# A change to a kernel

A Trainium2 kernel in raw Bass. Each change is traced through the code before it is run; then its result is given, and at the end why.

## The inputs

From the reference program:

~~~python
D_MODEL = 1024
BATCH = 1
SEQ = 512
DEPTH = 1
CTX_LEN = 256
GRID_W = 64
FOURIER_W = 512
FOURIER_GROUPS = 8
RWKV_W = D_MODEL - FOURIER_W
HEAD = 64
N_HEADS = RWKV_W // HEAD
N_DIR = 2
DECAY_RANK = 64
ICLR_RANK = 64
GATE_RANK = 128
D_FF = 2816
RWKV_PROJ_W = 3 * RWKV_W + N_DIR * DECAY_RANK + N_DIR * ICLR_RANK + GATE_RANK
PROJ_W = FOURIER_W + RWKV_PROJ_W
NORM_EPS = 1e-6
GN_EPS = 64e-5
KK_EPS = 1e-12
N_HEADS_2 = 8
HEAD_DIM = 64
D_ATT = N_HEADS_2 * HEAD_DIM
WIN_ROWS_MAX = 8
WIN_COLS = 16
D_CONV = 512
CONV_WIDTH = 31
N_GROUPS = 4
EXPERTS_PER_GROUP = 8
N_EXPERTS = N_GROUPS * EXPERTS_PER_GROUP
TOP_K_IN_GROUP = 2
D_EXPERT = 512
MOE_BLOCK = 128
NEG_INF = -1e30
Q0 = 0
K0 = Q0 + D_ATT
V0 = K0 + D_ATT
GLU0 = V0 + D_ATT
GA0 = GLU0 + 2 * D_CONV
GB0 = GA0 + D_MODEL
D_IN = GB0 + D_MODEL
_drawn_inputs = setup_inputs
def setup_inputs(seed=0):
    out = dict(first_inputs(seed))
    for name, value in second_inputs(seed + 1).items():
        if name != "x":
            out[name + "_2"] = value
    return out
def setup_inputs(seed=0):
    import zlib
    import numpy as np
    out = dict(_drawn_inputs(seed))
    spreads = {}
    factors = {'ctx': 3.136,
     'c_ctx': 5.579,
     'norm1_g': 2.714,
     'norm2_g': 3.098,
     'decay_w2': 8.0,
     'iclr_a2': 5.759,
     'k_k': 8.0,
     'k_a': 5.389,
     'gn_g': 8.0,
     'gn_b': 8.0,
     'fourier_g': 4.579,
     'ffn_conv_b': 6.745,
     'ctx_2': 3.907,
     'b_mod_2': 6.845,
     'norm_mix_2': 8.0,
     'rpb_2': 8.0,
     'conv_b_2': 8.0,
     'conv_ln_g_2': 8.0,
     'conv_ln_b_2': 8.0,
     'norm_ffn_2': 4.977,
     'b_router_group_2': 8.0,
     'b_router_expert_2': 8.0,
     'final_norm_2': 2.832}
    for name, (base, spread) in spreads.items():
        noise = np.random.default_rng([zlib.crc32(name.encode()), seed]).standard_normal(out[name].shape)
        drawn = base * np.exp(spread * noise) if base else spread * noise
        out[name] = jnp.asarray(drawn.astype(out[name].dtype))
    for name, factor in factors.items():
        out[name] = (out[name] * factor).astype(out[name].dtype)
    return out
~~~

## The kernel

This version passes the check below. Parts that the changes do not touch are left out, as marked.

~~~python
import numpy as np
import concourse.bass as bass
import concourse.mybir as mybir
from concourse.alu_op_type import AluOpType as ALU
ACT = mybir.ActivationFunctionType
F32 = mybir.dt.float32
I32 = mybir.dt.int32
U32 = mybir.dt.uint32
AX = mybir.AxisListType.X
ADD, SUB, MUL, MAX = ALU.add, ALU.subtract, ALU.mult, ALU.max
P = 128
D, KD = 1024, 8
SEQ, CTX = 512, 256
ALL = CTX + SEQ
GRID_W, ROWS = 64, SEQ // 64
CH, KC = 512, 4
HEAD = 64
CHUNK = 64
N_CTX, N_CHUNK = CTX // CHUNK, ALL // CHUNK
# ... lines 20 to 34 left out
BLOCK, SPAN = 16, 32
WINDOW, BIAS_OF = (0, 8, 24, 32), (0, 1, 1, 2)
def columns(fields):
    at, out = 0, {}
# ... lines 39 to 42 left out
FIELDS = [
# ... lines 44 to 46 left out
    ("b_mod", 48), ("norm_mix", 8), ("norm_ffn", 8),
    ("conv2_w", 31 * 4), ("conv2_b", 4), ("ln_g", 4), ("ln_b", 4), ("router_b", 36),
# ... lines 49 to 55 stand in the diff
def tiled(w, cols):
    k, m = w.shape
# ... lines 58 to 64 left out
def shape_constants():
    c = np.zeros((P, N_CONST), np.float32)
    p = np.arange(P)
    c[:, CAT["ident"]:][:, :128] = np.eye(P)
    c[:, CAT["ones"]:][:, :128] = 1
    c[:, CAT["head_ones"]:][:, :128] = p[:, None] // HEAD == p[None] // HEAD
# ... lines 71 to 79 stand in the diff
    c[:, CAT["upto"]:][:, :128] = (p[:, None] // CHUNK == p[None] // CHUNK) & (p[:, None] <= p[None])
    c[p, CAT["head_sum"] + 6 + p // HEAD] = 1
    for ct in range(4):
        c[:, CAT["head_spread"] + P * ct:][:, :P] = p[:, None] % 32 == 2 * ct + p[None] // HEAD
    c[:, CAT["before"]:][:, :128] = p[:, None] < p[None]
    for y in range(3):
        of, at = p[:, None] % BLOCK + (0, 16, 48)[y], np.arange(SPAN)[None] + (0, 8, 32)[y]
        start = np.clip(of - 8, 0, GRID_W - 16)
        c[:, CAT["window_neg"] + SPAN * y:][:, :SPAN] = np.where((at >= start) & (at < start + 16), 0, NEG)
    c[:, CAT["iota"]:][:, :P] = np.arange(P)[None]
    c[:, CAT["over_at"]:][:, :7] = SUBROWS * np.arange(1, 8)[None]
    c[:, CAT["turn_at"]:][:, :N_COLS + 1] = P * np.arange(N_COLS + 1)[None]
# ... lines 92 to 111 left out
def window_bias(rpb):
    q, row, col = np.arange(P)[:, None, None, None], np.arange(ROWS)[None, None, :, None], np.arange(SPAN)[None, None, None, :]
# ... lines 114 to 116 left out
def lay_out(i):
# ... lines 118 to 139 left out
    for name, a, b in (("cc1", "c", "c_ctx"), ("cc2", "c_2", "c_ctx_2")):
        both = np.stack([one[a][0], one[b]])
# ... lines 142 to 170 left out
class Core:
    def __init__(self, nc, d, out):
        self.nc, self.d, self.out = nc, d, out
        self.mem = nc.alloc_sbuf_tensor("mem", [P, 53100], F32)
        self.psum = nc.alloc_psum_tensor("psum", [P, 4096], F32)
        self.bank = [self.psum[:, 512 * i:512 * i + 512] for i in range(8)]
        self.vec = self.mem[:, 0:N_COL]
        self.const = self.mem[:, N_COL:N_COL + N_CONST]
        at = N_COL + N_CONST
# ... lines 180 to 189 left out
        self.free_at = at
# ... lines 191 to 208 left out
    def c(self, name, i=0, n=128):
        return self.const[:, CAT[name] + i:CAT[name] + i + n]
    def at(self, words, n):
        assert self.free_at + words + n <= 53100, (self.free_at + words + n)
        return self.mem[:, self.free_at + words:self.free_at + words + n]
# ... lines 214 to 229 left out
    def send_weights(self, sp, upto=None):
# ... lines 231 to 259 left out
        last = pe.matmul(bank[g:g + 32, :], k.c("pick", 31 - j // 4, 32), x, start=j < 4, stop=j >= len(pieces) - 4, skip_group_check=True)
# ... lines 261 to 263 left out
        last = pe.matmul(bank[:, at + 16 * q:at + 16 * q + 8], rows[:, P * q:P * q + P], k.c("by_piece", 0, 8),
                         start=True, stop=True, skip_group_check=True)
# ... lines 266 to 281 left out
class Applied:
    def __init__(self, k, name, src, dst, parts, gain, shift, after=None):
        self.src, self.dst, self.parts, self.gain, self.shift, self.after = src, dst, parts, gain, shift, after
        self.done = k.sem(name + "_applied")
    def apply(self, act):
        for kt in range(KD):
            if self.after:
                act.wait_ge(self.after, kt + 1)
            for i, (a, n) in enumerate(self.parts):
                act.activation(self.dst[:, kt, a:a + n], self.src[:, kt, a:a + n], ACT.Identity, bias=self.shift(kt, i),
                               scale=self.gain(kt, i)).then_inc(self.done, 1)
# ... lines 293 to 374 left out
            dve.tensor_scalar(mod[:, 8:16], mod[:, 8:16], 1.0, None, ADD).then_inc(s["scale"], 1)
# ... lines 376 to 382 left out
    def __init__(self, k, name, work, stat, spread, tiles=KD, second=None, stat2=None):
# ... lines 384 to 387 left out
        self.root, self.inverse = k.at(work + 1024 * n, P), k.at(work + 1024 * n + P, P)
# ... lines 389 to 394 left out
        ins = act.activation(halved(out) if len(src.shape) == 3 else out, src, ACT.Square)
# ... lines 396 to 400 left out
        for n, bank in enumerate((self.stat, self.stat2) if self.second else (self.stat,)):
# ... lines 402 to 503 left out
def factor_stage(k, A, R, K, B, r, kf, kk, vf, bonus_v, chunk_decay, wd, ad, lora, w0_rows, landed, store, r_dram, r_stored, temps):
    nc = k.nc
    W4 = ALL // 4
    ring = lambda at, n: k.mem[:, k.ring_at + at:k.ring_at + at + n]
    sig = ring(0, 6144).rearrange("p (t d c) -> p t d c", t=6, d=2)
    squares = ring(6144, 2 * ALL).rearrange("p (n w) -> p n w", n=2)
    root, inverse = ring(7680, W4), ring(7680 + W4, W4)
# ... lines 511 to 523 left out
    with nc.Block("factors") as block:
# ... lines 525 to 645 left out
        def _(dve):
            def bonus(ct):
                dve.wait_ge(s["bonus_mm"], 2 * ct + 2)
                dve.tensor_tensor(bonus_v[:, ct], k.bank[4 + ct][:, :], vf[:, ct, CTX:ALL], MUL).then_inc(s["bonus"], 1)
# ... lines 650 to 652 left out
            dve.memset(e_upto[0][:, :, 0], 1.0).then_inc(s["ones"], 1)
            dve.wait_ge(s["root"], 1)
            dve.reciprocal(inverse, root).then_inc(s["inverse"], 1)
            dve.memset(e_upto[1][:, :, 0], 1.0).then_inc(s["ones"], 1)
# ... lines 657 to 663 left out
            for u, (ct, d) in enumerate(units):
# ... lines 665 to 672 left out
                dve.wait_ge(s["scale"], u + 1)
# ... lines 674 to 685 left out
                dve.tensor_tensor(K[:, d, ct], t2, e_inv[u % 2], MUL).then_inc(s["k_done"], 1)
                dve.wait_ge(s["kk_a"], u + 1)
                dve.tensor_tensor(B[:, d, ct], B[:, d, ct], e_inv[u % 2], MUL).then_inc(s["b_done"], 1)
# ... lines 689 to 691 left out
def solve_blocks(eng, x, n, tmp, step, count):
    for j in range(31):
# ... lines 694 to 696 left out
        eng.tensor_tensor(part, x[:, 0:j + 1, j:j + 1].broadcast_to(shape),
                          n[:, j + 1:32, j:j + 1].rearrange("p i o -> p o i").broadcast_to(shape), MUL).then_inc(step, 1)
# ... lines 699 to 717 stand in the diff
    x_dram = nc.dram_tensor("scan_inverse", [N_CHUNK, 32, 1024], F32, kind="Internal").ap()
    batch = lambda x, b: x[4 * b:4 * b + 4].rearrange("n q c -> (n q) c")
    block = lambda x, c, h, b: x[c].rearrange("(q h b) (r c) -> h b r q c", h=2, b=2, r=32)[h, b]
    part = lambda h, b: slice(64 * h + 32 * b, 64 * h + 32 * b + 32)
# ... lines 722 to 729 stand in the diff
    over = lambda x, n=8: x.rearrange("p (q t) -> p q t", q=1).broadcast_to([x.shape[0], n, x.shape[1]])
    eye, eye_right = k.c("eye64", 0, 64), k.c("eye64", 32, 32)
    latent = lambda p: max(0, p - N_CTX)
    both = [(q, h) for q in range(8) for h in range(2)]
    piece = lambda x, q, h, p: x[heads[h], q // 4, q % 4, 64 * p:64 * p + 64]
    all_r = R.rearrange("p d c t -> p (d c t)")
    dft_tokens = all_r.rearrange("p (x t n) -> p x t n", x=2, t=4)
    dft_channels = ring(7680, 256)
# ... lines 738 to 743 stand in the diff
        @block_.sync
        def _(sp):
# ... lines 746 to 753 left out
            def inverse_out(b, src, step, n):
                sp.wait_ge(s[step], n)
                sp.dma_start(batch(x_dram, b), src).then_inc(s["x_out"], 16)
# ... lines 757 to 763 stand in the diff
                    for b in range(2):
                        sp.dma_start(X[part(h, b), c % 4, :, 32 * b:32 * b + 32], block(x_dram, c, h, b)).then_inc(s[f"x_in{c % 4}"], 16)
# ... lines 766 to 770 left out
            sp.wait_ge(s["v_mm"], 12)
# ... lines 772 to 775 left out
            sp.wait_ge(s["mixed"], KC)
            sp.dma_start(mixed_dram, before_y).then_inc(s["mixed_out"], 16)
            sp.wait_ge(s["tokens_mm"], KC)
            sp.dma_start(R, r_dram).then_inc(s["r_in"], 16)
# ... lines 780 to 784 left out
            for c in range(5, 8):
                inverse_in(c)
# ... lines 787 to 793 stand in the diff
            sp.wait_ge(s["loaded"], 16 * len(loads))
        @block_.gpsimd
        def _(pool):
            pool.memset(ring(4096, 2048), 0.0).then_inc(s["zeroed"], 1)
            pool.wait_ge(s["v_mm"], 12)
            pool.dma_start(dft_channels, k.d["chan_dft"]).then_inc(s["dft"], 16)
            pool.dma_start(before_y, uf_dram).then_inc(s["dft"], 16)
            pool.wait_ge(r_stored, 128)
            for x in range(2):
                pool.dma_start(all_r[:, 2048 * x:2048 * x + 2048], k.d["seq_dft"][x]).then_inc(s["tables"], 16)
            for b in (1, 2):
                if b == 1:
                    pool.wait_ge(s["v_mm"], 12)
                else:
                    pool.wait_ge(s["x_out"], 32)
                pool.memset(xb_p, 0.0).then_inc(s["zeroed"], 1)
                pool.wait_ge(s["zeroed"], b + 1)
# ... lines 811 to 814 left out
        def _(pe):
# ... lines 816 to 820 left out
            def columns_v(i):
                d, n = divmod(i, 6)
                bank = (G1, G2, G3, G4)[i % 4]
                if i >= 4:
                    pe.wait_ge(s[("v_even", "v_odd")[i % 2]], i // 2 - 1)
                if i == 6:
                    pe.wait_ge(s["vr"], 8)
                for c in range(2):
                    for ct in range(KC):
                        for h in range(2):
                            src = vf[:, ct] if d == 0 else vr[ct]
# ... lines 832 to 847 stand in the diff
                    pe.wait_ge(s["x"], p - 1 if p < 4 else p)
                for q, h in both:
# ... lines 850 to 864 stand in the diff
            def inverse(p, q, h, bank):
                last = pe.matmul(bank[heads[h], 256 + 32 * q:288 + 32 * q], TT[heads[h], q], E[heads[h], q], start=True, stop=True,
                                 skip_group_check=True)
                if (q, h) == both[-1]:
                    last.then_inc(s["q_mm"], 1)
            def whole_inverse(p, bank):
# ... lines 871 to 906 stand in the diff
                at = (3, 5)[ct % 2] * 512
                for t in range(4):
                    last = pe.matmul(k.psum[:, at + 256 * t:at + 256 * t + 256], uf[:, ct, P * t:P * t + P], dft_channels,
                                     start=True, stop=True, skip_group_check=True)
                last.then_inc(s["channels_mm"], 1)
            def tokens(ct):
                pe.wait_ge(s["channels"], ct + 1)
                pe.wait_ge(s["tables"], 32)
                if ct >= 2:
                    pe.wait_ge(s["mixed"], ct - 1)
# ... lines 917 to 919 left out
                last.then_inc(s["tokens_mm"], 1)
            first_banks = (GL, GU, GS, GY)
            for c in range(4):
                lower(c, first_banks[c])
            for i in range(12):
                columns_v(i)
                if i == 3:
                    for c in range(4, 8):
                        pe.wait_ge(s["n"], c - 3)
# ... lines 929 to 941 stand in the diff
            channels(2)
            tokens(1)
            channels(3)
            tokens(2)
            pe.wait_ge(s["mixed"], 2)
            corner(0, GL)
            tokens(3)
# ... lines 949 to 962 stand in the diff
            pe.wait_ge(s["n"], 10)
# ... lines 964 to 1011 stand in the diff
                if p == 0:
# ... lines 1013 to 1015 left out
                if p >= 2:
                    act.wait_ge(s["s_mm"], p - 1)
                if p >= N_CTX + 2:
                    act.wait_ge(s["y_mm"], latent(p) - 1)
                act.wait_ge(s["v_even"], 6)
                act.wait_ge(s["v_odd"], 6)
# ... lines 1022 to 1040 stand in the diff
            for i in range(0, 12, 2):
                act.wait_ge(s["v_mm"], i + 1)
                act.activation(columns_of_v(i), turned_v(i), ACT.Copy).then_inc(s["v_even"], 1)
            def take_channels(ct):
                act.wait_ge(s["channels_mm"], ct + 1)
                if ct >= 2:
                    act.wait_ge(s["tokens_mm"], ct - 1)
                at = (3, 5)[ct % 2] * 512
                act.activation(parts[ct % 2].rearrange("p t m -> p (t m)"), k.psum[:, at:at + 1024], ACT.Copy).then_inc(s["channels"], 1)
# ... lines 1050 to 1056 stand in the diff
            take_channels(2)
            take_mixed(1)
            take_channels(3)
            take_mixed(2)
# ... lines 1061 to 1078 stand in the diff
        def _(dve):
            def take_n(c, bank):
                dve.wait_ge(s["l_mm"], c + 1)
# ... lines 1082 to 1097 stand in the diff
            dve.memset(S, 0.0).then_inc(s["s"], 1)
            dve.tensor_copy(TT[:, :, 32:64], over(eye_right)).then_inc(s["tt"], 1)
            dve.memset(xb_d, 0.0).then_inc(s["s_sum"], 1)
            def take_v(i):
                dve.wait_ge(s["v_mm"], i + 1)
                dve.tensor_copy(columns_of_v(i), turned_v(i)).then_inc(s["v_odd"], 1)
# ... lines 1104 to 1110 left out
                take_v(i)
            dve.wait_ge(s["s_sum"], 1)
# ... lines 1113 to 1135 stand in the diff
                    dve.tensor_tensor(S, S, chunk_decay[:, p, :].rearrange("p (q t) -> p q t", t=1).broadcast_to([P, 8, 64]),
                                      MUL).then_inc(s["s"], 1)
                if p >= N_CTX:
                    dve.wait_ge(s["y_mm"], latent(p + 1))
                    if p == N_CTX:
                        dve.wait_ge(s["mixed_out"], 16)
                    for d in range(2):
                        c = p - N_CTX if d == 0 else N_CHUNK - 1 - p
                        y = Y[:, :, 64 * c:64 * c + 64]
                        new = GY[:, 256 * d:256 * d + 256].rearrange("p (c t) -> p c t", c=4)
                        new = new if d == 0 else new[:, :, ::-1]
# ... lines 1147 to 1156 stand in the diff
    squares = k.at(work + 2048, 4 * SEQ).rearrange("p (c t) -> p c t", c=4)
    root, inverse = k.at(work + 4096, P), k.at(work + 4096 + P, P)
    quarters = lambda x: x.rearrange("p (j w) -> p j w", j=4)
    s = {n: k.sem("rwkv_out_" + n) for n in ("mean_mm", "centred", "sq", "var_mm", "root", "inverse", "spread", "scaled", "based",
                                            "gate_mm", "done")}
    with nc.Block("rwkv_out") as block:
# ... lines 1163 to 1166 left out
        def _(pe):
            for ct in range(KC):
                pe.matmul(k.bank[ct][:, :], k.c("head_ones"), Y[:, ct], start=True, stop=True).then_inc(s["mean_mm"], 1)
# ... lines 1170 to 1182 left out
            pe.wait_ge(s["inverse"], 1)
# ... lines 1184 to 1190 left out
        def _(act):
# ... lines 1192 to 1199 left out
            act.activation(root, k.bank[0][:, 0:P], ACT.Sqrt, bias=k.v("eps_gn"), scale=1.0 / HEAD).then_inc(s["root"], 1)
# ... lines 1201 to 1203 left out
        def _(dve):
# ... lines 1205 to 1209 left out
            dve.reciprocal(inverse, root).then_inc(s["inverse"], 1)
# ... lines 1211 to 1224 left out
        self.banks, self.mod, self.rhs_ready, self.norm, self.before = [k.bank[b] for b in banks], mod, rhs_ready, norm, before
# ... lines 1226 to 1396 left out
        self.k, self.x, self.squares, self.bank = k, x, squares, bank
        self.root, self.inverse = k.at(work, 64), k.at(work + 64, 64)
# ... lines 1399 to 1428 left out
def ffn_stage(k, norm2, x1, gain, shift, h, hidden, work, down_args, mod_args, norm, context_args):
# ... lines 1430 to 1446 left out
    with nc.Block("ffn_up") as block:
# ... lines 1448 to 1513 left out
        def _(dve):
# ... lines 1515 to 1547 left out
            dve.tensor_scalar(total, norm.stat[:, 0:P], 1e-6 / D, 1e-12, MUL, ADD).then_inc(s["both"], 1)
            dve.wait_ge(s["both"], 1)
# ... lines 1550 to 1555 left out
def block_one(k):
# ... lines 1557 to 1568 left out
    rows, two = slice(0, P), [(d, slice(HEAD * d, HEAD * d + HEAD)) for d in range(2)]
# ... lines 1570 to 1578 left out
    vf, kf, r = three(22528, 4, ALL), three(35584, 4, ALL), three(38656, 4, SEQ)
# ... lines 1580 to 1587 left out
    A, R, K, B = four(0, ALL), four(6144, SEQ), four(10240, ALL), four(16384, ALL)
    bonus_v, Y, kk = three(25600, 4, SEQ), three(27648, 4, SEQ), three(25600, 4, ALL)
    chunk_decay = k.mem[:, k.decay_at:k.decay_at + 96].rearrange("p (n q) -> p n q", q=8)
    uf_dram = nc.dram_tensor("fourier_in", [P, 4 * SEQ], F32, kind="Internal").ap()
    r_dram = nc.dram_tensor("scan_r", [P, 2, KC, SEQ], F32, kind="Internal").ap()
    mixed_dram = nc.dram_tensor("fourier_out", [P, 4 * SEQ], F32, kind="Internal").ap()
    r_stored = k.sem("scan_r_stored")
    temps = (k.at(28672, 780), k.at(34048, 2 * ALL), k.at(31744, ALL), k.at(30208, ALL), k.at(40704, SEQ))
    factor_stage(k, A, R, K, B, r, kf, kk, vf, bonus_v, chunk_decay, wd, ad, lora, w0_rows, landed, (uf_dram, k.at(6144, 2048)), r_dram, r_stored, temps)
    context_of = lambda at: three(at, 8, ALL)[:, :, 0:CTX]
    x_low, x_high, mixed_at = context_of(0), context_of(10240), context_of(16384)
    x = lambda m: (x_low, x_high)[m // 4][:, 2 * (m % 4):2 * (m % 4) + 2]
    mixed = lambda ct: mixed_at[:, 2 * ct:2 * ct + 2]
# ... lines 1601 to 1607 stand in the diff
    rwkv_out_stage(k, Y, bonus_v, gd, g2, cat[:, 4:8], mixed, 30208, fourier_norm)
    x1, h2 = three(30208, KD, SEQ), three(35840, KD, SEQ)
    k.frees_later([k.number("w_out", g) for g in range(4)], "w_out_summed", 2)
    norm2, gains2 = Norm(k, "norm2", 22528, k.bank[4], k.bank[6]), k.small[:, 16:24]
    w_out_stage(k, cat, mixed, lambda m: m1[:, 16 + m, 0:1], x, x1, fourier_norm, norm2, gains2)
    hidden = three(0, KF, SEQ)
    x2 = three(17408, KD, SEQ)
    def down(m):
        out = []
        for half in range(2):
            g = k.number("w_down", 2 * m + half)
            w = k.slot(g, 11 * P).rearrange("p (k m) -> p k m", k=11)
            out.append((g, [(w[:, i], 11 * half + i) for i in range(11)]))
# ... lines 1621 to 1633 left out
        ins = pool.tensor_tensor(b, b, neg, ADD)
    ins.then_inc(done, 1)
def in_proj2_stage(k, x2, context, x, h, q, kf, v_tok, v_win, upad, sig, gate_a, gate_b, conv, bias0):
# ... lines 1637 to 1651 left out
    with nc.Block("in_proj2") as block:
        @block.sync
        def _(sp):
# ... lines 1655 to 1658 left out
            for b in range(4):
                for row in range(ROWS):
                    a, to = 64 * (row % 2) + WINDOW[b], SPAN * (row % 4)
# ... lines 1662 to 1695 left out
        def _(act):
            for kt in range(KD):
                act.wait_ge(s["normal"], kt + 1)
                act.activation(h[:, kt, CTX:ALL], h[:, kt, CTX:ALL], ACT.Identity, bias=shift[:, kt, 0:1],
                               scale=gain_f[:, kt:kt + 1]).then_inc(s["applied"], 1)
            for kt in range(KD):
                act.activation(h[:, kt, 0:CTX], context[:, kt], ACT.Identity, bias=shift[:, kt, 1:2],
                               scale=gain[:, kt, 1:2]).then_inc(s["applied"], 1)
            for i, (g, kind, t) in enumerate(units):
# ... lines 1705 to 1712 left out
                elif kind == "v":
                    half = g - k.number("w_in2_v", 0)
# ... lines 1715 to 1746 left out
def attention_stage(k, q, kf, v_ctx, v_win, att, biases, sums, work_p, work_t):
# ... lines 1748 to 1753 left out
    total, inverse = (sums[:, a:a + 16].rearrange("p (n u) -> p n u", n=2) for a in (8, 24))
    s = {n: k.sem("att_" + n) for n in ("masked", "s_mm", "biased", "neg", "exp", "turned", "pt", "av_mm", "inverse", "spread", "divisor", "out")}
    landed = [k.sem(f"att_bias_landed_{i}") for i in range(2)]
    heads = (slice(0, 64), slice(64, 128))
    scores_of = lambda u: k.psum[:, 1024 * (u % 2):1024 * (u % 2) + 1024].rearrange("p (h w) -> p h w", h=2)
    with nc.Block("attention") as block:
# ... lines 1760 to 1773 left out
        def _(pe):
            def scores(u):
# ... lines 1776 to 1778 left out
                for part in range(2):
                    for h in range(2):
                        r = heads[h]
                        keys = grid(kf[r, pair, CTX:ALL])[:, :, WINDOW[b]:WINDOW[b] + SPAN] if part == 0 else kf[r, pair, 0:CTX]
# ... lines 1783 to 1969 left out
def route_stage(k, x, spread, gain, shift, experts, h, weights, table, h_dram, w_router, work, at_rows, gather, gate, gate_row):
# ... lines 1971 to 1993 left out
    X, chosen = (spare[:, a:a + 256].rearrange("p (i a n) -> p i a n", i=2, a=4) for a in (3072, 3328))
# ... lines 1995 to 2007 left out
    with nc.Block("route") as block:
# ... lines 2009 to 2021 left out
        def _(pe):
# ... lines 2023 to 2029 left out
            for kt in range(KD):
                apply.ready(pe, kt, 0)
                half = slice(64 * (kt % 2), 64 * (kt % 2) + 64)
# ... lines 2033 to 2091 left out
            def over(x, n):
                return x.broadcast_to([P, 4, n])
# ... lines 2094 to 2140 left out
            step(dve.tensor_tensor_scan(upto, k.c("ones", 0, 33), chain, 0.0, MUL, ADD))
# ... lines 2142 to 2167 left out
                dve.tensor_scalar(diagonal[:, kt], k.c("ident"), gate(kt), None, MUL).then_inc(s["diagonal"], 1)
# ... lines 2169 to 2198 left out
        self.last = [k.sem(f"moe_last_landed_{i}") for i in range(2)]
# ... lines 2200 to 2263 left out
    def both_experts(pe, bank, name, n, xs, tiles, cols=slice(0, 512)):
        pair = [experts.weights(name, n, h) for h in range(2)]
# ... lines 2266 to 2291 left out
        for half in range(2):
# ... lines 2293 to 2298 left out
        pair = [experts.weights("w_downe", n, h)[0] for h in range(2)]
# ... lines 2300 to 2352 left out
            def over(o):
                n = N_TURN + o
                sp.wait_ge(down_mm, n)
                for h in range(2):
                    e = sp.value_load(k.over_i[0:1, 2 * o + h:2 * o + h + 1], min_val=0, max_val=N_EXP - 1)
                    for i, name in enumerate(("w_gate", "w_upe", "w_downe")):
                        experts.load(sp, name, e, 2 * i + h)
# ... lines 2360 to 2369 left out
            def over(o):
                gather(pool, N_TURN + o)
                scatter(pool, N_TURN + o)
                pool.wait_ge(stored[o % 2], 8 * N_TURN + 16 * (o // 2 + 1))
# ... lines 2374 to 2385 left out
            def over(o):
                n = N_TURN + o
                turn_x(pe, n)
                gate_up(pe, n)
                turn_hidden(pe, n)
                down(pe, n)
# ... lines 2392 to 2397 left out
            def over(o):
                act_part(act, N_TURN + o)
                act_silu(act, N_TURN + o)
# ... lines 2401 to 2409 left out
            def over(o):
                n = N_TURN + o
                dve_hidden(dve, n)
                dve_turned(dve, n)
                dve_rows(dve, n)
# ... lines 2415 to 2419 left out
    total, root, inverse = (k.small[:, a:a + 4] for a in (0, 4, 8))
    s = {n: k.sem("combine_" + n) for n in ("first", "both", "square", "root", "inverse", "out", "stored")}
    landed = [k.sem(f"combine_landed_{tt}") for tt in range(4)]
    eight = lambda x: x.rearrange("p (k n) -> p k n", k=KD)
# ... lines 2424 to 2449 left out
                dve.scalar_tensor_tensor(out=a, in0=b, scalar=weights[:, tt, 1:2], in1=a, op0=MUL, op1=ADD).then_inc(s["both"], 1)
# ... lines 2451 to 2544 left out
~~~

## The check

Each version is built for the chip and then run in the instruction-level simulator with its race detector on. The run must end, and the outputs must be finite and agree with the reference within bounds. A version can fail by a data race, a semaphore race, a deadlock, NaN or inf, wrong values, a read of memory that it has not written, or a refusal by the build. The simulator fills memory that was never written with NaN and refuses most reads of bytes that still belong to an earlier tile. The race detector takes semaphore waits and drains, with what follows from them, as order. Queue order serves between TensorE's matmuls and transposes, except in the row-tile case below; on another engine it does not order a compute instruction's write after an earlier compute instruction's read, whatever the distance. It also counts as data races, when nothing orders them, two engines on one PSUM bank and 32-partition quadrant, reads included; two matmuls from different row tiles of one tiling mode into one bank and quadrant; and two Pool instructions in which different Q7 cores both read or both write the same 16 partitions, the cores being counted from each operand's start partition. A wait on an engine's compute instruction covers its earlier compute instructions. Most reads of SBUF or PSUM bytes last written under another tensor's name are refused, padding included.

## Change 1, to the kernel above

~~~diff
--- before.py
+++ after.py
@@ -49,7 +49,7 @@
     ("eps_norm", 1), ("eps_gn", 1), ("eps_kk", 1), ("zero", 1), ("cc1", 16), ("cc2", 16),
 ]
 COL, N_COL = columns(FIELDS)
-CONSTS = [("ident", 128), ("ones", 128), ("head_ones", 128), ("eye64", 64), ("scan_l", 64), ("scan_f", 128), ("scan_r", 64), ("by_row", 2),
+CONSTS = [("ident", 128), ("ones", 128), ("head_ones", 128), ("eye64", 64), ("scan_l", 64), ("scan_a", 128), ("scan_r", 64), ("by_row", 2),
           ("upto", 128), ("head_sum", 38), ("head_spread", 4 * 128), ("before", 128), ("window_neg", 3 * 32),
           ("iota", 128), ("over_at", 7), ("turn_at", N_COLS + 1), ("slot_value", 16), ("pick", 63), ("by_piece", 8), ("quarter", 4 * 128)]
 CAT, N_CONST = columns(CONSTS)
@@ -71,9 +71,7 @@
     s, t = p[:, None] % CHUNK, np.arange(CHUNK)[None]
     c[:, CAT["eye64"]:][:, :64] = s == t
     c[:, CAT["scan_l"]:][:, :64] = -1.0 * (t < s)
-    c[:, CAT["scan_f"]:][:, :128] = 1
-    for h in range(2):
-        c[HEAD * h:HEAD * h + HEAD, CAT["scan_f"] + HEAD * h:][:, :HEAD] = (t < s)[:HEAD]
+    c[:, CAT["scan_a"]:][:, :128] = np.tile(t > s, 2)
     c[:, CAT["scan_r"]:][:, :64] = s <= t
     for t2 in range(2):
         c[t2::32, CAT["by_row"] + t2] = 1
@@ -699,19 +697,22 @@
         eng.wait_ge(step, count + 2 * j + 1)
         last = eng.tensor_tensor(x[:, 0:j + 1, j + 1:32], x[:, 0:j + 1, j + 1:32], part, ADD).then_inc(step, 1)
     return last
-def scan_stage(k, A, R, K, B, vf, Y, chunk_decay, work, after_v, before_y, r_dram, r_stored, uf_dram, mixed_dram, loads):
+def scan_stage(k, A, R, K, B, vf, Y, chunk_decay, work, after_v, before_y, r_at, r_dram, r_stored, uf_dram, mixed_dram, loads):
     nc = k.nc
     ring = lambda at, n: k.mem[:, k.ring_at + at:k.ring_at + at + n]
     pair = lambda x, n: x.rearrange("p (q c) -> p q c", q=n)
     blocks = lambda x: x.rearrange("p (r c) -> p r c", r=32)
     N = ring(0, 4096).rearrange("p (n q c) -> p n q c", n=8, q=8)
     X = ring(4096, 2048).rearrange("p (n q c) -> p n q c", n=4, q=8)
-    F, TT, E, tmp_d = pair(ring(6144, 1024), 8), pair(ring(7168, 512), 8), pair(ring(7680, 256), 8), ring(7936, 256)
+    Mka, Z, TT, E, tmp_d = pair(ring(6144, 512), 8), pair(ring(6656, 512), 8), pair(ring(7168, 512), 8), pair(ring(7680, 256), 8), ring(7936, 256)
     V = work[:, 0:6144].rearrange("p (d n c) -> p d n c", d=2, n=N_CHUNK)
     nb_d, xb_d, nb_p, xb_p = (work[:, 6144 + 1024 * i:6144 + 1024 * (i + 1)] for i in range(4))
     S, tmp_p = pair(work[:, 10240:10752], 8), work[:, 10752:11008]
     two = lambda x: x.rearrange("p (h q c) -> p h q c", h=2, q=8)
-    KB, W, Mr = (two(after_v[:, 1024 * i:1024 * (i + 1)]) for i in range(3))
+    grouped = lambda x: x.rearrange("p (i g c) -> p i g c", i=2, g=8)
+    KB = [grouped(after_v[:, 1024 * i:1024 * i + 1024]) for i in range(2)]
+    Mr = [grouped(after_v[:, 2048:3072]), grouped(work[:, 0:1024])]
+    of = lambda x, q, h: x[:, q // 4, 4 * h + q % 4]
     UV = [two(nb_d), two(xb_d)]
     vr = [x[:, 768 * i:768 * i + 768] for x in (before_y, work[:, 8192:10240]) for i in range(2)]
     n_dram = nc.dram_tensor("scan_lower", [N_CHUNK, 32, 1024], F32, kind="Internal").ap()
@@ -722,8 +723,8 @@
     GL, G1, G2, G3, G4, GU, GS, GY = k.bank
     s = {n: k.sem("scan_" + n) for n in (
         "l_mm", "n", "n_out0", "n_out1", "n_out2", "blocks0", "blocks1", "blocks2", "step_d", "step_p", "x_out",
-        "x_in0", "x_in1", "x_in2", "x_in3", "zeroed", "vr", "v_mm", "v_even", "v_odd", "f_mm", "f", "tt", "e_mm", "e", "q_mm", "x",
-        "dft", "tables", "channels_mm", "channels", "tokens_mm", "mixed", "mixed_out", "r_in", "loaded", "w_mm", "w", "kb_mm", "kb", "mr_mm", "mr", "uv", "u_v", "u_mm", "u0", "u1", "s_mm", "s_sum", "s", "y_mm", "y")}
+        "x_in0", "x_in1", "x_in2", "x_in3", "zeroed", "vr", "v_mm", "v_even", "v_odd", "tt", "e_mm", "e", "q_mm", "x",
+        "dft", "tables", "channels_mm", "channels", "tokens_mm", "mixed", "mixed_out", "r_in", "loaded", "ka_mm", "ka", "kr_mm", "kb", "mr", "uv", "mv_mm", "z_mm", "z0", "z1", "u_mm", "u0", "u1", "s_mm", "s_sum", "s", "y_mm", "y")}
     heads = (slice(0, 64), slice(64, 128))
     col = lambda q, n=64: slice(n * q, n * q + n)
     eight = lambda x: x.rearrange("p (q t) -> p q t", q=8)
@@ -738,6 +739,9 @@
     uf = before_y.rearrange("p (c t) -> p c t", c=KC)
     token_banks = (GY, GL, GY, GU)
     parts = [after_v[:, 1024 + 1024 * i:2048 + 1024 * i].rearrange("p (t m) -> p t m", t=4) for i in range(2)]
+    eye_at = N_COL + CAT["eye64"]
+    eye_and = lambda h, at: k.mem[heads[h], eye_at:2 * at - eye_at].rearrange("p (x d) -> p x d", x=2)[:, :, 0:64]
+    half = lambda i, x: k.psum[:, 512 + 1024 * i:1536 + 1024 * i].rearrange("p (g x t) -> p g x t", g=8, x=2)[:, :, x]
     columns_of_v = lambda i: V[:, i // 6, 2 * (i % 6):2 * (i % 6) + 2]
     turned_v = lambda i: (G1, G2, G3, G4)[i % 4][:, :].rearrange("p (n c) -> p n c", n=2)
     with nc.Block("scan") as block_:
@@ -757,7 +761,7 @@
                 sp.wait_ge(s["x_out"], 16 * (b + 1))
             def inverse_in(c):
                 if c >= 4:
-                    sp.wait_ge(s["w_mm"], c - 3)
+                    sp.wait_ge(s["u_mm"], c - 3)
                 else:
                     sp.wait_ge(s["zeroed"], 1)
                 for h in range(2):
@@ -787,7 +791,7 @@
             inverse_out(2, xb_p, "step_p", 126)
             for c in range(8, 12):
                 inverse_in(c)
-            sp.wait_ge(s["kb_mm"], N_CTX + 1)
+            sp.wait_ge(s["kr_mm"], 2 * N_CTX + 1)
             sp.wait_ge(s["mixed_out"], 16)
             for to, src in loads:
                 sp.dma_start(to, src).then_inc(s["loaded"], 16)
@@ -832,16 +836,28 @@
                             last = pe.matmul(bank[heads[1 - h], col(4 * c + ct)], src[heads[h], 64 * (2 * n + c):64 * (2 * n + c) + 64],
                                              eye[heads[h]], start=True, stop=True, skip_group_check=True)
                 last.then_inc(s["v_mm"], 1)
-            def turned_a(p, q, h):
-                at = 128 * (q % 4) + 64 * h
-                pe.matmul((G1, G2)[q // 4][heads[1 - h], at:at + 64], piece(A, q, h, p), eye[heads[h]], start=True, stop=True,
-                          skip_group_check=True)
-            def keys_of_a(p, q, h):
-                at = 128 * (q % 4) + 64 * (1 - h)
-                last = pe.matmul((G1, G2)[q // 4][heads[1 - h], at:at + 64], piece(A, q, h, p), piece(K, q, h, p), start=True, stop=True,
-                                 skip_group_check=True)
-                if q % 4 == 3 and h == 1:
-                    last.then_inc(s["f_mm"], 1)
+            def own_keys(p, beside=None):
+                if p == 0:
+                    pe.wait_ge(s["kb"], 1)
+                elif p == 1:
+                    pe.wait_ge(s["ka"], 1)
+                else:
+                    pe.wait_ge(s["kb"], 2 * p - 1)
+                    if p > N_CTX:
+                        pe.wait_ge(s["mr"], 2 * latent(p - 1) + 1)
+                if beside is not None:
+                    inverse_ready(beside)
+                for q, h in both:
+                    last = pe.matmul(G1[heads[1 - h], col(q)], piece(K, q, h, p), piece(A, q, h, p), start=True, stop=True,
+                                     skip_group_check=True)
+                    if beside is not None:
+                        inverse(beside, q, h, GL)
+                last.then_inc(s["ka_mm"], 1)
+            def from_v(p, q, h):
+                last = pe.matmul(GU[heads[1 - h], col(q)], Mka[heads[1 - h], q], V[heads[1 - h], q // 4, p, col(q % 4)], start=q == 0,
+                                 stop=False, skip_group_check=True)
+                if (q, h) == both[-1]:
+                    last.then_inc(s["mv_mm"], 1)
             def corner(p, bank):
                 pe.wait_ge(s[f"x_in{p % 4}"], 64 * (p // 4 + 1))
                 if p >= 2:
@@ -850,15 +866,26 @@
                     last = pe.matmul(bank[heads[h], 32 * q:32 * q + 32], N[part(h, 1), p % 8, q], X[part(h, 1), p % 4, q, 32:64],
                                      start=True, stop=True, skip_group_check=True)
                 last.then_inc(s["e_mm"], 1)
-            def columns_kb(p):
-                if p == 1:
+            def keys(p, i):
+                if p:
+                    pe.wait_ge(s["kb"], 2 * p + i - 1)
+                    if i == 0:
+                        pe.wait_ge(s["ka"], p + 1)
+                if p > N_CTX:
+                    pe.wait_ge(s["mr"], 2 * latent(p) + i - 1)
+                if p == 1 and i == 1:
                     pe.wait_ge(s["n"], N_CHUNK)
-                for q, h in both:
-                    bank = (G3, G4)[h]
-                    pe.matmul(bank[heads[h], col(q)], piece(B, q, h, p), eye[heads[h]], start=True, stop=True, skip_group_check=True)
-                    last = pe.matmul(bank[heads[1 - h], col(q)], piece(K, q, h, p), eye[heads[h]], start=True, stop=True,
-                                     skip_group_check=True)
-                last.then_inc(s["kb_mm"], 1)
+                if p == N_CTX and i == 0:
+                    pe.wait_ge(s["r_in"], 16)
+                n = 128 if p >= N_CTX else 64
+                for q in range(4 * i, 4 * i + 4):
+                    for h in range(2):
+                        bank, at = k.bank[1 + 2 * i + h], 128 * (q % 4)
+                        columns = eye_and(h, r_at + SEQ * q + 64 * latent(p)) if p >= N_CTX else eye[heads[h]]
+                        pe.matmul(bank[heads[h], at:at + n], piece(B, q, h, p), columns, start=True, stop=True, skip_group_check=True)
+                        last = pe.matmul(bank[heads[1 - h], at:at + n], piece(K, q, h, p), columns, start=True, stop=True,
+                                         skip_group_check=True)
+                last.then_inc(s["kr_mm"], 1)
             def inverse_ready(p):
                 pe.wait_ge(s["tt"], p + 2)
                 pe.wait_ge(s["e"], p + 1)
@@ -871,36 +898,6 @@
                 inverse_ready(p)
                 for q, h in both:
                     inverse(p, q, h, bank)
-            def state_factors(p):
-                pe.wait_ge(s["f"], 2 * (p + 1))
-                pe.wait_ge(s["x"], p + 1)
-                for q, h in both:
-                    for to in range(2):
-                        last = pe.matmul((G1, G2)[h][heads[to], col(q)], F[heads[1 - h], q, heads[to]], X[heads[1 - h], p % 4, q],
-                                         start=True, stop=True, skip_group_check=True)
-                last.then_inc(s["w_mm"], 1)
-            def u_of_v(p, beside=None):
-                if beside is not None:
-                    inverse_ready(beside)
-                pe.wait_ge(s["w"], p + 1)
-                pe.wait_ge(s["uv"], p + 1)
-                if p:
-                    pe.wait_ge(s["u0"], p)
-                    pe.wait_ge(s["u1"], p)
-                for q, h in both:
-                    last = pe.matmul(GU[heads[h], col(q)], W[heads[1 - h], h, q], UV[p % 2][heads[1 - h], h, q], start=q == 0, stop=False,
-                                     skip_group_check=True)
-                    if beside is not None:
-                        inverse(beside, q, h, GL)
-                last.then_inc(s["u_v"], 1)
-            def read(p):
-                pe.wait_ge(s["kb"], p + 1)
-                for q, h in both:
-                    bank = (G3, G4)[h]
-                    r = R[heads[h], q // 4, q % 4, 64 * latent(p):64 * latent(p) + 64]
-                    pe.matmul(bank[heads[h], col(q)], piece(B, q, h, p), r, start=True, stop=True, skip_group_check=True)
-                    last = pe.matmul(bank[heads[1 - h], col(q)], piece(K, q, h, p), r, start=True, stop=True, skip_group_check=True)
-                last.then_inc(s["mr_mm"], 1)
             def channels(ct):
                 if ct >= 2:
                     pe.wait_ge(s["channels"], ct - 1)
@@ -929,13 +926,12 @@
                         lower(c, first_banks[c - 4])
             pe.wait_ge(s["v_even"], 6)
             pe.wait_ge(s["v_odd"], 6)
-            for q, h in both:
-                turned_a(0, q, h)
-                keys_of_a(0, q, h)
-            columns_kb(0)
+            keys(0, 0)
+            keys(0, 1)
+            own_keys(0)
             pe.wait_ge(s["dft"], 32)
             pe.wait_ge(s["n"], 8)
-            pe.wait_ge(s["kb"], 1)
+            pe.wait_ge(s["kb"], 2)
             channels(0)
             channels(1)
             tokens(0)
@@ -949,14 +945,16 @@
             whole_inverse(0, GL)
             corner(1, GS)
             lower(8, G3)
-            state_factors(0)
             whole_inverse(1, GS)
             corner(2, GL)
             lower(9, G4)
             pe.wait_ge(s["mixed"], KC)
-            u_of_v(0)
+            pe.wait_ge(s["ka"], 1)
+            for q, h in both:
+                from_v(0, q, h)
             whole_inverse(2, GL)
             corner(3, GS)
+            own_keys(1)
             pe.wait_ge(s["n"], 9)
             lower(10, G3)
             whole_inverse(3, GS)
@@ -964,48 +962,51 @@
             lower(11, G4)
             for p in range(N_CHUNK):
                 more = p + 1 < N_CHUNK
+                ahead = p + 2 if 2 <= p < N_CHUNK - 2 else None
                 pe.wait_ge(s["s"], p + 1)
-                pe.wait_ge(s["u_v"], p + 1)
-                for q, h in both:
-                    last = pe.matmul(GU[heads[h], col(q)], W[heads[h], h, q], S[heads[h], q], start=False, stop=True,
-                                     skip_group_check=True)
-                    if more:
-                        turned_a(p + 1, q, h)
-                last.then_inc(s["u_mm"], 1)
                 if p > N_CTX:
                     pe.wait_ge(s["y"], latent(p))
                 for q, h in both:
+                    last = pe.matmul(GU[heads[1 - h], col(q)], piece(A, q, h, p), S[heads[h], q], start=False, stop=True,
+                                     skip_group_check=True)
+                    if (q, h) == both[-1]:
+                        last.then_inc(s["z_mm"], 1)
                     if p >= N_CTX:
                         pe.matmul(GY[heads[h], col(q)], S[heads[h], q], R[heads[h], q // 4, q % 4, 64 * latent(p):64 * latent(p) + 64],
                                   start=q == 0, stop=False, skip_group_check=True)
+                if more:
+                    keys(p + 1, 0)
+                pe.wait_ge(s["z0"], p + 1)
+                pe.wait_ge(s["z1"], p + 1)
+                pe.wait_ge(s["x"], max(4, p + 1))
+                for q, h in both:
+                    last = pe.matmul(GS[heads[h], col(q)], X[heads[1 - h], p % 4, q], Z[heads[1 - h], q], start=True, stop=True,
+                                     skip_group_check=True)
+                    if (q, h) == both[-1]:
+                        last.then_inc(s["u_mm"], 1)
                     if more:
-                        keys_of_a(p + 1, q, h)
-                ahead = p + 2 if 2 <= p < N_CHUNK - 2 else None
+                        from_v(p + 1, q, h)
+                if more:
+                    keys(p + 1, 1)
                 if ahead:
                     corner(ahead, GL)
                 pe.wait_ge(s["u0"], p + 1)
                 pe.wait_ge(s["u1"], p + 1)
+                pe.wait_ge(s["uv"], p + 1)
                 if more:
-                    if p == 0:
-                        pe.wait_ge(s["x"], 4)
+                    pe.wait_ge(s["kb"], 2 * p + 2)
                     for q, h in both:
-                        last = pe.matmul(GS[heads[h], col(q)], KB[:, h, q], UV[p % 2][:, h, q], start=True, stop=True,
+                        last = pe.matmul(GS[heads[h], col(q)], of(KB[p % 2], q, h), UV[p % 2][:, h, q], start=True, stop=True,
                                          skip_group_check=True)
                     last.then_inc(s["s_mm"], 1)
                 if p >= N_CTX:
                     pe.wait_ge(s["mr"], 2 * latent(p + 1))
                     for q, h in both:
-                        last = pe.matmul(GY[heads[h], col(q)], UV[p % 2][:, h, q], Mr[:, h, q], start=False, stop=True,
+                        last = pe.matmul(GY[heads[h], col(q)], UV[p % 2][:, h, q], of(Mr[p % 2], q, h), start=False, stop=True,
                                          skip_group_check=True)
                     last.then_inc(s["y_mm"], 1)
-                if more:
-                    columns_kb(p + 1)
-                    state_factors(p + 1)
-                    if p + 1 == N_CTX:
-                        pe.wait_ge(s["r_in"], 16)
-                    if p + 1 >= N_CTX:
-                        read(p + 1)
-                    u_of_v(p + 1, ahead)
+                if p + 2 < N_CHUNK:
+                    own_keys(p + 2, ahead)
         @block_.scalar
         def _(act):
             def copy_v(p):
@@ -1022,19 +1023,14 @@
                 for h in range(2):
                     ins = act.activation(UV[p % 2][heads[1 - h], h].rearrange("p (d q) c -> p d (q c)", d=2), V[heads[1 - h], :, p], ACT.Copy)
                 ins.then_inc(s["uv"], 1)
-            def take_kb(p):
-                act.wait_ge(s["kb_mm"], p + 1)
-                for h in range(2):
-                    ins = act.activation(KB[:, h], eight((G3, G4)[h][:, :]), ACT.Copy)
-                ins.then_inc(s["kb"], 1)
+            def take_kb(p, i):
+                act.wait_ge(s["kr_mm"], 2 * p + i + 1)
+                if p >= 2:
+                    act.wait_ge(s["s_mm"], p - 1)
+                act.activation(KB[p % 2][:, i], half(i, 0), ACT.Copy).then_inc(s["kb"], 1)
             def take_x(p, bank):
                 act.wait_ge(s["q_mm"], p + 1)
                 act.activation(X[:, p % 4, :, 32:64], eight(bank[:, 256:512]), ACT.Copy).then_inc(s["x"], 1)
-            def take_w(p):
-                act.wait_ge(s["w_mm"], p + 1)
-                for h in range(2):
-                    ins = act.activation(W[:, h], eight((G1, G2)[h][:, :]), ACT.Copy)
-                ins.then_inc(s["w"], 1)
             for ct in range(KC):
                 for a, n in ((0, CTX), (CTX, SEQ)):
                     act.activation(vr[ct][:, a:a + n], vf[:, ct, a:a + n][:, ::-1], ACT.Copy).then_inc(s["vr"], 1)
@@ -1050,7 +1046,8 @@
             def take_mixed(ct):
                 act.wait_ge(s["tokens_mm"], ct + 1)
                 act.activation(uf[:, ct], token_banks[ct][:, :], ACT.Copy).then_inc(s["mixed"], 1)
-            take_kb(0)
+            take_kb(0, 0)
+            take_kb(0, 1)
             take_channels(0)
             take_channels(1)
             take_mixed(0)
@@ -1061,18 +1058,20 @@
             copy_v(0)
             take_mixed(3)
             take_x(0, GL)
-            take_w(0)
             take_x(1, GS)
             take_x(2, GL)
             take_x(3, GS)
             for p in range(N_CHUNK):
                 more = p + 1 < N_CHUNK
+                act.wait_ge(s["z_mm"], p + 1)
+                act.activation(Z[heads[0]], eight(GU[heads[0], :]), ACT.Copy).then_inc(s["z0"], 1)
+                if more:
+                    take_kb(p + 1, 0)
                 act.wait_ge(s["u_mm"], p + 1)
-                act.activation(UV[p % 2][heads[0], 0], eight(GU[heads[0], :]), ACT.Copy, scale=-1.0).then_inc(s["u0"], 1)
+                act.activation(UV[p % 2][heads[0], 0], eight(GS[heads[0], :]), ACT.Copy, scale=-1.0).then_inc(s["u0"], 1)
                 if more:
+                    take_kb(p + 1, 1)
                     copy_v(p + 1)
-                    take_kb(p + 1)
-                    take_w(p + 1)
                     if 2 <= p < N_CHUNK - 2:
                         take_x(p + 2, GL)
         @block_.vector
@@ -1082,16 +1081,25 @@
                 if c >= 8:
                     dve.wait_ge(s["e_mm"], c - 7)
                 dve.tensor_tensor(N[:, c % 8], eight(bank[:, :]), over(k.c("scan_l", 0, 64)), MUL).then_inc(s["n"], 1)
-            def take_f(p):
-                for i, bank in enumerate((G1, G2)):
-                    dve.wait_ge(s["f_mm"], 2 * p + i + 1)
-                    dve.tensor_tensor(F[:, 4 * i:4 * i + 4], bank[:, :].rearrange("p (q t) -> p q t", q=4),
-                                      over(k.c("scan_f", 0, 128), 4), MUL).then_inc(s["f"], 1)
-            def take_corner(p, bank):
+            def take_ka(p):
+                dve.wait_ge(s["ka_mm"], p + 1)
+                if p:
+                    dve.wait_ge(s["mv_mm"], p)
+                dve.tensor_tensor(Mka, eight(G1[:, :]), over(k.c("scan_a", 0, 64)), MUL).then_inc(s["ka"], 1)
+            def take_mr(p, i):
+                dve.wait_ge(s["kb"], 2 * p + i + 1)
+                if p >= N_CTX + 2:
+                    dve.wait_ge(s["y_mm"], latent(p) - 1)
+                if p == N_CTX + 1:
+                    dve.wait_ge(s["mv_mm"], N_CTX)
+                    dve.wait_ge(s["uv"], N_CTX)
+                dve.tensor_tensor(Mr[p % 2][:, i], half(i, 1), over(k.c("scan_r", 0, 64)), MUL).then_inc(s["mr"], 1)
+            def turn_corner(p):
                 dve.wait_ge(s[f"x_in{p % 4}"], 64 * (p // 4 + 1))
                 if p:
                     dve.wait_ge(s["q_mm"], p)
                 dve.transpose(TT[:, :, 0:32], X[:, p % 4, :, 0:32]).then_inc(s["tt"], 1)
+            def take_corner(p, bank):
                 dve.wait_ge(s["e_mm"], p + 1)
                 dve.tensor_tensor(E, eight(bank[:, 0:256]), over(eye_right), ADD).then_inc(s["e"], 1)
             first_banks = (GL, GU, GS, GY)
@@ -1113,23 +1121,36 @@
             dve.memset(xb_d[:, 0:1024:33], 1.0).then_inc(s["step_d"], 1)
             dve.wait_ge(s["blocks0"], 16)
             solve_blocks(dve, blocks(xb_d), blocks(nb_d), tmp_d, s["step_d"], 1)
-            take_f(0)
+            take_ka(0)
+            turn_corner(0)
             take_corner(0, GL)
+            turn_corner(1)
             take_corner(1, GS)
             take_n(8, G3)
+            turn_corner(2)
             take_corner(2, GL)
             take_n(9, G4)
+            turn_corner(3)
             take_corner(3, GS)
+            take_ka(1)
             take_n(10, G3)
             take_n(11, G4)
             for p in range(N_CHUNK):
                 more = p + 1 < N_CHUNK
+                ahead = 2 <= p < N_CHUNK - 2
+                dve.wait_ge(s["z_mm"], p + 1)
+                dve.tensor_copy(Z[heads[1]], eight(GU[heads[1], :])).then_inc(s["z1"], 1)
+                if more and p + 1 >= N_CTX:
+                    take_mr(p + 1, 0)
+                if ahead:
+                    turn_corner(p + 2)
                 dve.wait_ge(s["u_mm"], p + 1)
-                dve.tensor_scalar(UV[p % 2][heads[1], 1], eight(GU[heads[1], :]), -1.0, None, MUL).then_inc(s["u1"], 1)
+                dve.tensor_scalar(UV[p % 2][heads[1], 1], eight(GS[heads[1], :]), -1.0, None, MUL).then_inc(s["u1"], 1)
+                if more and p + 1 >= N_CTX:
+                    take_mr(p + 1, 1)
+                if ahead:
+                    take_corner(p + 2, GL)
                 if more:
-                    take_f(p + 1)
-                    if 2 <= p < N_CHUNK - 2:
-                        take_corner(p + 2, GL)
                     dve.wait_ge(s["s_mm"], p + 1)
                     dve.tensor_tensor(S, S, eight(GS[:, :]), ADD).then_inc(s["s_sum"], 1)
                     dve.wait_ge(s["s_sum"], p + 2)
@@ -1147,10 +1168,8 @@
                         first = p < N_CTX + (N_CHUNK - N_CTX) // 2
                         ins = dve.tensor_copy(y, new) if first else dve.tensor_tensor(y, y, new, ADD)
                     ins.then_inc(s["y"], 1)
-                if more and p + 1 >= N_CTX:
-                    dve.wait_ge(s["mr_mm"], latent(p + 2))
-                    for h in range(2):
-                        dve.tensor_tensor(Mr[:, h], eight((G3, G4)[h][:, :]), over(k.c("scan_r", 0, 64)), MUL).then_inc(s["mr"], 1)
+                if p + 2 < N_CHUNK:
+                    take_ka(p + 2)
 def rwkv_out_stage(k, Y, bonus_v, gate_in, g2, rw, mixed, work, norm):
     nc = k.nc
     centred = k.at(work, 4 * SEQ).rearrange("p (c t) -> p c t", c=4)
@@ -1601,7 +1620,7 @@
     cat, g2 = three(6144, 8, SEQ), k.at(38400, CH)
     loads = [(x(m), halved(d["x0"][:, m, CTX:ALL])) for m in range(KD)]
     loads += [(mixed_at, mixed_dram.rearrange("p (i w) -> p i w", i=8)), (g2, d["gate_g2"])]
-    scan_stage(k, A, R, K, B, vf, Y, chunk_decay, k.at(30208, 11008), k.at(22528, 3072), k.at(27648, 2048), r_dram, r_stored,
+    scan_stage(k, A, R, K, B, vf, Y, chunk_decay, k.at(30208, 11008), k.at(22528, 3072), k.at(27648, 2048), k.free_at + 6144, r_dram, r_stored,
                uf_dram, mixed_dram, loads)
     k.retire()
     fourier_norm = Norm(k, "fourier_norm", 23808, k.bank[1], k.bank[5], tiles=KC)
~~~

### Trace

1. Hunks in order.
   - The constant `scan_f` becomes `scan_a` (128 columns, same width) with value `t > s`.
   - `scan_stage` gains `r_at`. F in the ring splits into Mka (6144..6656) and Z (6656..7168). KB is doubled over `after_v` 0..2048. Mr becomes `after_v` 2048..3072 and `work` 0..1024. W goes.
   - Semaphores f_mm, f, w_mm, w, kb_mm, mr_mm and u_v go; ka_mm, ka, kr_mm, mv_mm, z_mm, z0 and z1 come.
   - `eye_and` and `half` are added. SP waits move to u_mm and kr_mm.
   - PE gets own_keys, from_v and keys. ACT gets z0 and `take_kb(p, i)`. DVE gets take_ka, take_mr, turn_corner and z1.
   - The caller passes `k.free_at + 6144`.

2. Algebra. Formerly W[to,c] = sum_r F[r,to] X[r,c], with u = W^T [V; S]. Now `own_keys` gives K^T A as [s, t], masked by `scan_a` (t > s), which is the transpose of the old (t < s). `from_v` plus `piece(A)` on S builds Z[r], and `X[heads[1 - h], p % 4, q]` as lhsT yields u[c] = sum_r X[r,c] Z[r]. The -1 scales remain. The formulas agree. Token rows of head h sit at `heads[1-h]` in V, Mka, Z and X, and u lands at `heads[h]`, as UV needs.

3. Does `eye_and` address R? Its length 2*(at - eye_at), split by x=2, gives a step of at - eye_at, so x=1 starts at `at`. R is `four(6144, SEQ)`, so (d,c) = q gives 512*q, matching `SEQ * q + 64 * latent(p)`. The work area needs free_at + 41216 <= 53100, so free_at <= 11884 and at <= 22060. The slice end is at most 44120 - eye_at, inside 53100, and the step is below 32768. Dim 0 still steps one row. The Trainium skill limits a matmul output to one bank; 128*3+128 = 512 columns fits.

4. Layout of `half`: bank 1+2i+h, offset 128*(q%4) is group 4h+q%4, x 0 for the identity and 1 for R. `of` indexes [q//4, 4h+q%4]. These match, and with n=64 only x=0 is read.

5. Can row tiles collide in G1..G4? In `keys`, each bank holds one h only. `own_keys` uses G1 with h=0 to partitions 64-127 and h=1 to 0-63, so the quadrants differ. Against keys(p-1,0): own_keys(p) waits kb >= 2p-1, the count after take_kb(p-1,0). For p=5 it also waits mr >= 1, take_mr(4,0). In the other direction, keys(p,0) waits ka >= p+1, so take_ka(p) has read G1. Each is ordered through a completed PE increment.

6. GU mixes row tile 1-h (`from_v`) and row tile h (A on S) in one quadrant, and the old u_v wait is gone. What separates them?
   - p=0: from_v(0) precedes corner(3); whole_inverse(3) waits e >= 4, which DVE raises after e_mm >= 4 from corner(3). A PE completion covers earlier ones, so this is closed.
   - p=1 on: u_mm fires before the last from_v(p+1) matmul, so u0/u1 alone would not suffice. z(p+1), however, waits s >= p+2, which follows s_mm p+1, issued after every from_v(p+1).
   - z(p) before from_v(p+1): waits on z0 and z1, both after z_mm.

7. GS: u(0) waits x >= 4, so take_x(3) has read GS. The state matmuls wait u0 and u1. The next u follows s >= p+2, raised after DVE has read GS. For Z and u, ACT and DVE read different halves of GU and of GS. In the key banks take_mr waits kb, so ACT and DVE never read them together.

8. Buffers.
   - KB[1] overlays parts[0]: ACT has passed tokens_mm 4 in take_mixed(3). take_kb(p) waits s_mm >= p-1, the reader of chunk p-2.
   - Mr[0] overlays parts[1]; tokens(3) precedes keys(4) on PE.
   - Mr[1] overlays V d=0 chunks 0..3. First write is take_mr(5,0), with mv_mm >= 4 and uv >= 4, covering from_v(3) and copy_v(3). Those waits close it. Later, p=6 waits y_mm >= 1.
   - Mka: take_ka(p) waits mv_mm >= p. Z: z_mm of p+1 follows u(p) on PE, through the S chain.

9. Removed waits: u_of_v's uv wait moves ahead of the state matmul. DVE's u1(0) writes nb_d, which DVE read in solve_blocks; each read raised step_d and was waited on. u1(1) writes xb_d, read by the x_out DMA; that is behind sp's x_out wait, then x_in and PE. u0 and u1 occupy halves that copy_v does not write. ACT's reuse sits behind the preceding copy_v's s_mm and y_mm waits; DVE's sits behind u_mm, itself behind s and y.

10. X reuse: inverse_in(4) waits u_mm >= 1, and slot 0's last reader is u(0). c=11 waits u_mm >= 8, which is p=7. Loads: kr_mm >= 9 is keys(4,0), issued after z(3), so A's context columns are finished; K and B of chunk 3 ended with keys(3,1). The columns overwritten are chunks 0..3 only.

11. R reads: keys(4,0) waits r_in 16 in trip 3, before the GY matmuls of trip 4.

12. Deadlock, prelude: kb 2 needs both take_kb(0,*), which precede take_channels on ACT. turn_corner(1) waits q_mm 1 from whole_inverse(0), needing tt 2 and e 1, both raised. take_ka(1) waits ka_mm 2 and mv_mm 1, from own_keys(1) and from_v(0), which need only ka 1 and earlier corners.

13. Deadlock, trip p=4: keys(5,0) needs kb 9, ka 6, mr 1, all from trip 3 (take_ka(5) closes it). DVE: z1, take_mr(5,0) needing kb 11, turn_corner(6) needing q_mm 6 from trip 3 and inverse_in(6) with u_mm 3. PE reaches u after z0/z1, keys(5,1) with kb 10 and mr 2, and corner(6) with x 6. own_keys(6) needs kb 11, mr 3, tt 8, e 7; all are issued without PE. Trip 11 has no keys or own_keys, and take_ka stops at 11. No cycle is found.

14. take_mr(4) and the y product: mr >= 2 at p=4 equals `2 * latent(5)`. kb 2p+2 before the state product covers both halves. Each new counter is raised by one engine, so no wait can be met by a stranger's increment.

15. Weighing: the riskiest access is the two row tiles sharing GU after u_v was dropped; `pe.wait_ge(s["s"], p + 1)` closes it from p=1, and the e wait of whole_inverse(3) at p=0. Mr[1] over V is next, closed by its mv_mm and uv waits. Lines left out (copy_v's p=0 waits, parts of SP) stay unjudged. A pass is forecast.

Verdict before the run: it passes the check (chance of passing: 83 in 100).

### Result

The version passed the check.

## Why change 1 passed

A near version failed with a data race:

~~~text
PsumBankConflict: PSUM bank conflict (core 0): Activation READ(psum) and the earlier DVE READ(psum) both use PSUM bank 1, partitions 0-31, and nothing orders them: the earlier instruction is DVE instruction #379 and engine Activation is only synchronized with DVE instructions through #377.
Prior Instruction I-5148 : DVE TensorTensor wait:S[scan_kr_mm]>=9 out=[dt.float32@mem_set+36371:[[53100, 128], [1, 512]]] in=[dt.float32@psum_set+576:[[4096, 128], [128, 8], [1, 64]], dt.float32@mem_set+1492:[[53100, 128], [0, 8], [1, 64]]] op=AluOpType.mult  update:S[scan_mr]++1
[cut]
~~~

From that version to this one:

~~~diff
--- before.py
+++ after.py
@@ -1088,5 +1088,5 @@
                 dve.tensor_tensor(Mka, eight(G1[:, :]), over(k.c("scan_a", 0, 64)), MUL).then_inc(s["ka"], 1)
             def take_mr(p, i):
-                dve.wait_ge(s["kr_mm"], 2 * p + i + 1)
+                dve.wait_ge(s["kb"], 2 * p + i + 1)
                 if p >= N_CTX + 2:
                     dve.wait_ge(s["y_mm"], latent(p) - 1)
~~~

The easiest break was the new shared readers of G1 to G4. `keys` puts identity columns and R columns side by side in each bank. `half(i, 0)` is read by ACT in `take_kb`, and `half(i, 1)` by DVE in `take_mr`. The columns are disjoint, but the banks and quadrants are the same.

`dve.wait_ge(s["kb"], 2 * p + i + 1)` keeps this right: only ACT's `take_kb` raises `kb`, so DVE starts after that copy has completed. ACT's next read of those banks follows a `keys` call that has waited on `mr`.

The near version waited on `kr_mm` instead. Its message shows `S[scan_kr_mm]>=9`, which is 2*4+0+1, the call `take_mr(4, 0)`. The input at offset 576 is bank 1 plus 64, the R half. `take_kb(4, 0)` waits for the same `kr_mm` count, so both engines were released together. The Activation read is likely that copy; the message does not print it.

The rule, given by the message and by the Trainium skill's PSUM page, is that two engines must not touch one bank and 32-partition quadrant at once, reads included. The skill reports wrong data and an error on trn2 for such reads; this kernel on a chip is not run.

The trace in hindsight. The forecast was right. Step 7 decided it: "take_mr waits kb, so ACT and DVE never read them together" is exactly the pair in the near version's message, though the closing step ranked GU and `Mr[1]` as riskier.

Step 13 is false in "all are issued without PE": kb 11 follows kr_mm 11 from `keys(5, 0)`, and e 7 follows e_mm 7 from `corner(6)`. Both are earlier PE work, so there is still no cycle.

Step 12 is false in "need only ka 1 and earlier corners": `pe.wait_ge(s["mixed"], KC)` also stands before `from_v(0)`; `take_mixed(3)` on ACT meets it.

The pass settles the GU, overlay and deadlock doubts for the simulator, and the parts of `copy_v` and SP left unjudged.

To carry over. When a change packs two results into one PSUM bank and the same 32-partition quadrants and gives each to a different engine, check that the second reader waits on the first reader's completion, not merely on the matmul that feeds both.
